# A change to a kernel

A Trainium2 kernel in raw Bass. Each change is traced through the code before it is run; then its result is given, and at the end why.

## The inputs

From the reference program:

~~~python
D_MODEL = 1024
BATCH = 1
SEQ = 256
DEPTH = 2
N_A_LAYERS = max(1, DEPTH // 2)
N_B_LAYERS = DEPTH - N_A_LAYERS
D_RNN = 1536
N_RNN_BLOCKS = 16
RNN_BLOCK = D_RNN // N_RNN_BLOCKS
CONV_WIDTH = 4
RGLRU_C = 8.0
D_FF = -(-8 * D_MODEL // (3 * 256)) * 256
N_HEADS = 16
N_KV_GROUPS = 4
HEADS_PER_GROUP = N_HEADS // N_KV_GROUPS
D_QK = 96
D_V = 64
ROPE_DIMS = D_QK // 4
ROPE_THETA = 500000.0
CMP_BLOCK = 32
CMP_STRIDE = 16
CMP_HIDDEN = 256
SEL_BLOCK = 64
SEL_TOPK = 8
WINDOW = 512
Q_BLOCK = 128
N_BRANCH = 3
EPS = 1e-6
N_MIXERS = 2
N_A = (DEPTH + 1) // N_MIXERS
N_B = DEPTH // N_MIXERS
S5_WIDTH = D_MODEL
S5_GROUP = 16
S5_GROUPS = S5_WIDTH // S5_GROUP
S5_STATE = 64
S5_CHUNK = 128
S5_DT_MIN = 1e-3
S5_DT_MAX = 1e-1
N_HEADS_2 = 8
HEAD_DIM = D_MODEL // N_HEADS_2
ATTN_WIDTH = N_HEADS_2 * HEAD_DIM
MOBA_BLOCK = 256
MOBA_TOPK = 3
ROT_DIM = HEAD_DIM // 4
D_FF_2 = 2816
MACARON_WEIGHT = 0.5
_drawn_inputs = setup_inputs
def setup_inputs(seed=0):
    out = dict(first_inputs(seed))
    for name, value in second_inputs(seed + 1).items():
        if name != "x":
            out[name + "_2"] = value
    return out
def setup_inputs(seed=0):
    import zlib
    import numpy as np
    out = dict(_drawn_inputs(seed))
    spreads = {}
    factors = {'norm_g': 3.683,
     'a_conv_b': 3.6,
     'a_b_ra': 8.0,
     'a_b_ix': 8.0,
     'kv_norm_g': 8.0,
     'cmp_pos_k': 8.0,
     'cmp_pos_v': 3.093,
     'b_gate_bias': 8.0,
     'ffn_norm_2': 3.506,
     'mix_norm_2': 5.904,
     's5_a_re_2': 8.0,
     's5_b_re_2': 2.892,
     's5_b_im_2': 2.913,
     's5_c_re_2': 2.963,
     's5_c_im_2': 2.906,
     'moba_q_norm_2': 8.0,
     'moba_k_norm_2': 8.0}
    for name, (base, spread) in spreads.items():
        noise = np.random.default_rng([zlib.crc32(name.encode()), seed]).standard_normal(out[name].shape)
        drawn = base * np.exp(spread * noise) if base else spread * noise
        out[name] = __import__('jax').numpy.asarray(drawn.astype(out[name].dtype))
    for name, factor in factors.items():
        out[name] = (out[name] * factor).astype(out[name].dtype)
    return out
~~~

## The kernel

This version passes the check below. Parts that the changes do not touch are left out, as marked.

~~~python
from contextlib import ExitStack
import numpy as np
import concourse.bass as bass
import concourse.mybir as mybir
ALU = mybir.AluOpType
ACT = mybir.ActivationFunctionType
AX = mybir.AxisListType
F32 = mybir.dt.float32
F32R = mybir.dt.float32r
I32 = mybir.dt.int32
P = 128
T = 256
# ... lines 13 to 19 left out
GT = 3
# ... lines 21 to 30 left out
SPLIT = 4
# ... lines 32 to 34 left out
NG = 4
CB = 32
CS = 16
NC = (T - CB) // CS + 1
NA_CMASK = 3 * T + P
NA_TAB = NA_CMASK + 2 * NC
MO_TAB = 3 * T + P
NA_V_BANKS = ((5, 6), (7, 3))
# ... lines 43 to 50 left out
NA_SMALL = NA_GATE + 48
ST = 32
CH = 64
# ... lines 54 to 76 left out
HALF = {"w8": 8 * P, "w22": 11 * P, "w12": 6 * P}
# ... lines 78 to 89 left out
        dict(kind="ffn", gain="ffn_11", scale=0.5),
    ]
# ... lines 92 to 98 stand in the diff
def number_phases(phases):
    units, at = [], {k: 0 for k in HALF}
    hg = extra = 0
    for n, ph in enumerate(phases):
        ph["u0"] = len(units)
# ... lines 104 to 116 left out
    for ph in phases:
# ... lines 118 to 120 left out
def two_blocks(nc, ins, out, phases):
    units = number_phases(phases)
    n_halves = 2 * len(units)
    with ExitStack() as ctx:
        def sem(name):
            return ctx.enter_context(nc.semaphore(name))
        base = (nc.sbuf_base + 31) // 32 * 32
        place = [base]
        def sb(name, shape, dt=F32, at=None):
            size = int(np.prod(shape[1:])) * 4
            size = (size + 31) // 32 * 32
            if at is None:
                at = place[0]
                place[0] += size
                assert place[0] <= nc.sbuf_usable_end, (name, place[0])
            return nc.alloc_sbuf_tensor_at(name, list(shape), dt, offset=at)
        class Region:
            def __init__(self, start, end):
                self.at, self.end = start, end
            def sb(self, name, shape, dt=F32):
                size = (int(np.prod(shape[1:])) * 4 + 31) // 32 * 32
                t = sb(name, shape, dt, at=self.at)
                self.at += size
                assert self.at <= self.end, (name, self.at - self.end)
                return t
# ... lines 146 to 169 left out
        region = (place[0], nc.sbuf_usable_end // 32 * 32)
# ... lines 171 to 178 left out
        bank = [nc.alloc_psum_tensor(f"bank{b}", [P, 512], F32) for b in range(8)]
# ... lines 180 to 183 left out
        half_used = sem("half_used")
# ... lines 185 to 211 left out
        for ph in phases:
# ... lines 213 to 223 left out
        def phase_of(kind):
            return next((ph for ph in phases if ph["kind"] == kind), None)
# ... lines 226 to 259 left out
        def rec_f(g):
            slot = GT * (g % 2)
            return xb[:, slot:slot + GT, 0:T]
        na = Region(*region)
        hq = na.sb("hq", [P, 2, KT, T], F32R)
# ... lines 265 to 288 stand in the diff
        na_tab = na.sb("na_tab", [P, NA_TAB])
        na_small = na.sb("na_small", [P, NA_SMALL])
        kc_s = na.sb("kc_s", [P, NG * 32])
        sc_rows = [[prob[2][:, i, :] for i in range(2)], [raw[i][:, HALF["w8"] * 2:HALF["w8"] * 2 + T] for i in range(2)]]
        hk_s = na.sb("hk_s", [P, 2, NG * NC])
# ... lines 294 to 317 left out
        tabs_in = sem("tabs_in")
        hqhi_made = sem("hqhi_made")
        hq_made = sem("hq_made")
# ... lines 321 to 328 stand in the diff
        logits_scaled = sem("logits_scaled")
        gate_turned = sem("gate_turned")
        cmp_done = sem("cmp_done")
# ... lines 332 to 337 stand in the diff
        turned = sem("turned")
# ... lines 339 to 368 left out
        for ph in phases:
# ... lines 370 to 374 left out
        class Attention:
# ... lines 376 to 387 left out
            def step(self, n):
# ... lines 389 to 409 left out
        for ph in phases:
# ... lines 411 to 512 left out
        def _(sp):
            def load(unit, it=0, row_step=0):
                kind, row = units[unit]
                size = 2 * HALF[kind]
                if unit >= RAW:
                    sp.wait_ge(lo_made, 2 * (unit - RAW) + 2 + 2 * row_step * it)
                src = ins[kind]
                if unit == 0:
                    half = size // 2
                    sp.dma_start(raw[0][:, 0:half], src[row, :, 0:half]).then_inc(first_half_in, 16)
                    sp.wait_ge(x_in[0], 16)
                    sp.dma_start(raw[0][:, half:size], src[row, :, half:size]).then_inc(raw_loaded[0], 16)
                    sp.wait_ge(x_in[1], 16)
                    return
                if row_step:
                    src = src[bass.ds(row + row_step * it, 1)].rearrange("a p n -> p (a n)")
                else:
# ... lines 530 to 539 stand in the diff
                if run >= 2 * BODY:
                    trips = run // BODY
                    with sp.Fori(0, trips) as it:
                        for j in range(BODY):
                            load(unit + j, it, BODY)
                    unit += BODY * trips
                else:
                    for j in range(run):
                        load(unit + j)
                    unit += run
                    if unit == RAW and phase_of("rglru"):
                        sp.dma_start(gate_w[:, :, :], ins["gate_w"]).then_inc(gate_w_in, 16)
        @block.gpsimd
        def _(pool):
# ... lines 554 to 629 left out
            def rglru_phase(ph):
                for g in range(4):
                    slot = GT * (g % 2)
# ... lines 633 to 648 left out
            class Turns:
# ... lines 650 to 662 left out
                def rotate(self, src, dst, at, landed):
# ... lines 664 to 671 left out
                    pool.tensor_tensor(self.turn[0:n2, :, :], src[0:n2, :, :], cos, ALU.mult).then_inc(turn_step, 1)
                    pool.wait_ge(turn_step, 2 * n + 2)
                    pool.tensor_tensor(dst[0:n2, :, :], self.turn[0:n2, :, :], buf[0:n2, :, :], ALU.add).then_inc(turned, 1)
                def run(self, items):
                    base = self.n_turns
                    at = [None] * len(items)
                    for i, (src, _, ready) in enumerate(items):
                        pool.wait_ge(*ready)
                        at[i] = self.swap(src, (turned, base + i - 1) if base + i >= 2 else None)
# ... lines 681 to 683 left out
            def nsa_phase(ph):
# ... lines 685 to 696 stand in the diff
                pool.memset(score_c[:, :, :, :], 0.0).then_inc(pads_zero, 1)
                turns = Turns("nsa", na_tab, 12, swap_s, turn_s)
# ... lines 699 to 705 stand in the diff
                    return q_s[:, 2 * v:2 * v + 2, :]
# ... lines 707 to 709 left out
                def join_queries(i):
                    pool.wait_ge(proj_read, base + 13 + 3 * i)
                    for p in range(3):
                        pool.dma_start(q_s[32 * p:32 * p + 32, 12 + 2 * i:14 + 2 * i, :],
                                       q_s[96:P, 6 * i + p:6 * i + p + 4:3, :]).then_inc(joined[2 + i], 16)
# ... lines 715 to 739 left out
            def own(instruction):
                small[0] += 1
                instruction.then_inc(pool_step, 1)
                pool.wait_ge(pool_step, small[0])
# ... lines 744 to 804 left out
        def _(act):
# ... lines 806 to 852 left out
            def project(ph, half0, per_tile):
                for m in range(KT):
                    for j in range(per_tile):
                        split_hi(half0 + m * per_tile + j + SPLIT)
                    if ph["tables"] and m == 5:
                        s5_table()
                    after_tile(ph, m)
# ... lines 860 to 953 left out
            def attention(att, at_step, behind_exps={}):
                def exps(n):
                    job, branch, group, b, keys = att.step(n)
# ... lines 957 to 966 left out
                def keep(n):
                    job, branch, group, b, keys = att.step(n)
# ... lines 969 to 994 left out
            def nsa_phase(ph):
# ... lines 996 to 1004 stand in the diff
                    else:
                        act.wait_ge(joined[2 + u - 6], 48)
                    act.activation(qr_s[0:96, 2 * u:2 * u + 2, :], q_s[0:96, 2 * u:2 * u + 2, :], ACT.Copy).then_inc(q_copied, 1)
                def rows_of_scores(part):
                    act.wait_ge(sc_rows_done, part + 1)
                    for i in range(2):
                        act.activation(sc_rows[part][i], bank[4][:, T * i:T * i + T], ACT.Copy).then_inc(sc_rows_kept, 1)
                def compressed_exps(part):
                    act.wait_ge(sc_ready, part + 1)
                    x = score_c[:, :, 8 * part:8 * part + 8, 0:NC]
                    act.activation(x, x, ACT.Exp).then_inc(sc_exp, 1)
                def compressed_probs(part):
# ... lines 1017 to 1059 stand in the diff
                for j in range(22):
                    split_hi(half0 + j + SPLIT)
# ... lines 1062 to 1176 left out
        def _(dve):
# ... lines 1178 to 1214 left out
            def project(ph, half0, per_tile, banks=(2, 3)):
                for m in range(KT):
                    half = half0 + m * per_tile
                    if per_tile == 2:
                        split_lo(half + SPLIT)
                    dve.wait_ge(half_used, half + per_tile)
                    add_to_h(ph, m, bank[banks[m % 2]])
                    split_lo(half + per_tile - 1 + SPLIT)
                    if ph["next"]:
                        make_hg_lo(ph["next"], ph["next_hg"], m)
                    if ph["prep"] is not None:
                        make_weights(ph, PAIRS + m)
# ... lines 1227 to 1342 left out
            def own(instruction):
                steps[0] += 1
                instruction.then_inc(dve_step, 1)
                dve.wait_ge(dve_step, steps[0])
# ... lines 1347 to 1485 left out
            def attention(att, at_step):
                def maxima(n):
                    job, branch, group, b, keys = att.step(n)
# ... lines 1489 to 1497 left out
                def factor(n):
                    job, branch, group, b, keys = att.step(n)
# ... lines 1500 to 1530 left out
            def nsa_phase(ph):
                half0 = 2 * ph["u0"]
                base = proj_n["nsa"]
                def blocks(dst, src, rows, col, groups, pos):
                    windows = src[rows].rearrange("p g (n j) -> p g n j", j=CS)
                    n_rows = rows.stop - rows.start
                    for part in range(2):
                        dve.tensor_tensor(
                            dst[rows, CS * part:CS * part + CS, col:col + groups * NC].rearrange("p j (g n) -> p j g n", g=groups),
# ... lines 1540 to 1550 stand in the diff
                    x, y, buf = q_s[0:24, 2 * u:2 * u + 2, :], qr_s[0:24, 2 * u:2 * u + 2, :], swap_s[n % 2][0:24, :, :]
                    cos, sin = (na_tab[0:24, a * T:(a + 1) * T][:, None, :].broadcast_to([24, 2, T]) for a in range(2))
                    dve.wait_ge(q_copied, n + 1)
                    dve.wait_ge(swapped[n % 2], 32 * (n // 2 + 3))
                    several([dve.tensor_tensor(y, x, cos, ALU.mult),
                             dve.tensor_tensor(buf, buf, sin, ALU.mult)])
                    dve.tensor_tensor(y, y, buf, ALU.add).then_inc(q_turned, 1)
# ... lines 1558 to 1570 left out
                def compressed_maxima(part):
# ... lines 1572 to 1576 left out
                    dve.tensor_tensor(x, x, top[:, :, :, None].broadcast_to([P, 2, 8, NC]), ALU.subtract).then_inc(sc_ready, 1)
                def compressed_probs(part):
# ... lines 1579 to 1586 left out
                    own(dve.tensor_tensor(den, den, g0, ALU.mult))
# ... lines 1588 to 1594 stand in the diff
                        invert_by_token("nsa")
                    if 2 <= j < 10:
                        dve.wait_ge(hqhi_made, j - 1)
                        dve.scalar_tensor_tensor(hq_lo[:, j - 2, :], h[:, j - 2, :], gain("norm_10", j - 2),
                                                 hq_hi[:, j - 2, :].bitcast(F32), ALU.mult, ALU.subtract).then_inc(hq_made, 1)
                    if j in (1, 2, 4, 6, 8, 10, 12, 14):
                        dve.wait_ge(half_used, half0 + j + 1)
                    if j == 1:
                        take(kc_raw[:, 0, :], bank[0][:, 0:T], rstd[:, :])
                        take(kc_raw[:, 1, :], bank[FIRST_BANK["nsa"]][:, T:2 * T], rstd[:, :]).then_inc(proj_read, 1)
                    if j == 2:
                        take(kc_raw[:, 2, :], bank[1][:, 0:T], rstd[:, :]).then_inc(proj_read, 1)
                    if j == 4:
                        take(vc_raw[:, :, :], two(bank[2][:, :]), twice(rstd)).then_inc(proj_read, 1)
                    if j in (6, 8, 10):
                        take(kk_s[:, j - 6:j - 4, :], two(bank[{6: 3, 8: 0, 10: 1}[j]][:, :]), twice(rstd)).then_inc(proj_read, 1)
                    if j in (12, 14):
                        dst, banks = (v_sel, v_win)[j // 2 - 6], NA_V_BANKS[j // 2 - 6]
                        for b in range(2):
                            dve.tensor_scalar(dst[:, b, :], bank[banks[b]][:, 0:T], rstd_tok[:, b:b + 1], None, ALU.mult)\
                               .then_inc(proj_read, 1)
# ... lines 1616 to 1642 stand in the diff
                        dve.tensor_copy(hk_s[:, :, :], turned_t[:, 0, :, 0:NG * NC]).then_inc(hid_kept, 1)
                        for m in range(2):
                            for e in range(2):
                                for a in range(2):
                                    at = 2 * NC * e + NC * a
# ... lines 1648 to 1654 stand in the diff
                                        bank[7][0:96, 0:NG * NC].rearrange("p (g n) -> p g n", g=NG)).then_inc(cmp_kept, 1)
                        dve.wait_ge(cmp_done, 2)
                        dve.wait_ge(pads_zero, 3)
                        for i in range(4):
# ... lines 1659 to 1682 stand in the diff
                    dve.wait_ge(half_used, half0 + 18 + 2 * u)
                    for b in range(2):
                        dve.tensor_scalar(v_s[:, b, T * u:T * u + T], bank[MO_V_BANKS[u][b]][:, 0:T], rstd_tok[:, b:b + 1],
                                          None, ALU.mult).then_inc(proj_read, 1)
                for j in range(22):
# ... lines 1688 to 1691 left out
                    if j < 16 and j % 2:
                        u = j // 2
                        dve.wait_ge(half_used, half0 + j + 1)
# ... lines 1695 to 1887 left out
        def _(pe):
            def three_passes(psum, w_hi_ap, w_lo_ap, x_hi_ap, x_lo_ap, first, last, **kw):
                pe.matmul(psum, w_hi_ap, x_hi_ap, start=first, stop=False, **kw)
                pe.matmul(psum, w_hi_ap, x_lo_ap, start=False, stop=False, **kw)
                return pe.matmul(psum, w_lo_ap, x_hi_ap, start=False, stop=last, **kw)
# ... lines 1893 to 1895 left out
            def weights(half, it=0):
                pe.wait_ge(lo_made, half + 1 + 2 * BODY * it)
                return w_hi[half % SPLIT], w_lo[half % SPLIT]
# ... lines 1899 to 1934 left out
            def project(ph, half0, halves, per_half, x, ready):
                for m in range(KT):
                    if m >= 2:
                        pe.wait_ge(h_written, h_count(ph["hw"], m - 2))
                    k = 0
                    for j in range(halves):
                        hi, lo = weights(half0 + m * halves + j)
                        for q in range(per_half):
                            if m == 0:
                                ready(k)
                            last = wide_passes(bank[2 + m % 2], hi[:, q * P:(q + 1) * P], lo[:, q * P:(q + 1) * P],
                                               x[:, :, k, :], k == 0, k == halves * per_half - 1)
                            k += 1
                        last.then_inc(half_used, 1)
# ... lines 1949 to 2018 left out
            def rglru_phase(ph):
# ... lines 2020 to 2035 left out
                def project_recurrence(ph, half0):
                    def part(m, ks, used=0):
                        for k in ks:
                            hi, lo = weights(half0 + 2 * m + k // 6)
# ... lines 2040 to 2074 left out
            def token_major(half, side, psum):
                hi, lo = weights(half)
# ... lines 2077 to 2086 left out
            def attention(att, score, pv, step_waits, after_scores, at_step):
                def scores(n):
                    job, branch, group, b, keys = att.step(n)
# ... lines 2090 to 2100 left out
                def turn(n):
                    job, branch, group, b, keys = att.step(n)
# ... lines 2103 to 2136 left out
            def nsa_phase(ph):
                half0 = 2 * ph["u0"]
                base = proj_n["nsa"]
                two_from_hg(half0, [bank[0][:, 0:T], bank[FIRST_BANK["nsa"]][:, T:2 * T]], ph["hg"])
                mean_square_by_token(ph["norm"])
                for j, b, c in ((2, 1, 0), (3, 2, 0), (4, 2, 1), (5, 3, 0), (6, 3, 1), (7, 0, 0), (8, 0, 1), (9, 1, 0), (10, 1, 1)):
                    if j in (7, 9):
                        pe.wait_ge(proj_read, base + 1 + (j == 9))
                    from_hg(half0 + j, bank[b][:, c * T:(c + 1) * T])
                for j in range(11, 15):
                    if j == 13:
                        pe.wait_ge(proj_read, base + 4)
                    token_major(half0 + j, (j - 11) % 2, [bank[i] for i in NA_V_BANKS[(j - 11) // 2]])
                pe.wait_ge(hq_made, KT)
                hi, lo = weights(half0 + 15)
                for k in range(KT):
# ... lines 2153 to 2185 stand in the diff
                    pe.wait_ge(joined[2 + part], 48)
                    for e in range(2):
# ... lines 2188 to 2200 left out
                def compressed_probs(part):
# ... lines 2202 to 2204 left out
                    for b in range(2):
                        for a in range(2):
                            g = 2 * part + a
                            last = pe.transpose(bank[6][:, P * (2 * b + a):P * (2 * b + a) + P],
# ... lines 2209 to 2217 stand in the diff
                    for k in range(KT):
# ... lines 2219 to 2239 stand in the diff
                                             start=m == 0, stop=m == 1)
                        last.then_inc(cmp_done, 1)
                        for g in range(NG):
                            for m in range(2):
                                last = pe.matmul(bank[6][:, 64 * g:64 * g + 64], hv_rep[:, m, g, :],
                                                 na_small[:, NA_W2V + 64 * m:NA_W2V + 64 * m + 64], start=m == 0, stop=m == 1)
# ... lines 2246 to 2257 left out
                def step_waits(n):
                    group = att.step(n)[2]
                    pe.wait_ge(q_turned, 4)
                    pe.wait_ge(turned, turn_n["nsa"] + (4 if group < 2 else 8))
                    if n < 4:
# ... lines 2263 to 2270 stand in the diff
                    compressed_rows(1)
                    compressed_probs(0)
                def turned_and_kept():
                    compressed_turn(1)
                    kept_compressed(0)
# ... lines 2276 to 2282 stand in the diff
                def mean_of_heads(u):
                    pe.wait_ge(qksq_made, u + 1)
# ... lines 2285 to 2299 left out
                def values(u):
# ... lines 2301 to 2341 left out
            def s5_phase(ph):
# ... lines 2343 to 2392 left out
                def gate_products(i, columns):
                    side, mp = divmod(i, 4)
                    hi, lo = weights(half0 + 8 + i)
# ... lines 2396 to 2475 left out
        part = w[:, 4 * 96 * g:4 * 96 * (g + 1)]
# ... lines 2477 to 2480 left out
def halves_of(units):
    return [half for u in units for half in np.split(u, 2, axis=1)]
# ... lines 2483 to 2485 left out
    return np.stack([units_8(gate), units_8(up)], axis=1).reshape(-1, P, 2 * KT * P)
# ... lines 2487 to 2489 left out
    tiles = []
# ... lines 2491 to 2497 left out
    return np.stack(tiles, axis=1)
# ... lines 2499 to 2506 left out
def shape_tables():
    masked = np.float32(-1e30)
    q = np.arange(P)
    causal = np.zeros((P, T), np.float32)
    causal[:, P:] = np.where(q[None, :] <= q[:, None], np.float32(0), masked)
    ident = np.eye(P, dtype=np.float32)
    ends = np.arange(NC) * CS + CB - 1
    blocks = [np.where(ends[None, :] <= (q + P * b)[:, None], np.float32(0), masked) for b in range(2)]
    na_tab = np.concatenate([rotary_table(P, 12), causal, ident, *blocks], axis=1).astype(np.float32)
    mo_tab = np.concatenate([rotary_table(P, 16), causal, ident], axis=1).astype(np.float32)
# ... lines 2517 to 2528 stand in the diff
    k_cmp, v_cmp, k_sel, v_sel, k_win, v_win = np.split(kv, np.cumsum([gk, gv, gk, gv, gk]), axis=1)
# ... lines 2530 to 2535 left out
    gate_half = np.concatenate([gates, np.zeros((P, KT * P - gates.shape[1]), gates.dtype)], axis=1)
    arrays = {
        "x": i["x"][0].T.reshape(KT, P, T).transpose(1, 0, 2),
        "w8": np.concatenate([
            units_8(w_in),
# ... lines 2541 to 2547 stand in the diff
            gate_up(*ffn_2[0]),
            units_8(i["s5_w_in_2"][0]), units_k_outer(i["s5_w_glu_2"][0]), units_8(i["s5_w_out_2"][0]),
            gate_up(*ffn_2[1]), gate_up(*ffn_2[2]),
            units_8(qkv[:, :2 * D]), units_moving(qkv[:, 2 * D:], T), units_8(i["moba_w_out_2"][0]),
# ... lines 2552 to 2557 stand in the diff
        "norm_00": i["norm_g"][0, 0], "norm_01": i["norm_g"][0, 1], "norm_10": i["norm_g"][1, 0],
# ... lines 2559 to 2586 left out
        return np.stack([block_pairs(a).reshape(KT, 4, P, 32).transpose(2, 0, 1, 3).reshape(P, KT, P) for a in (re, im)], axis=2)
    def by_row(re, im):
        rows = np.stack([block_pairs(a).reshape(KT, 4, P, 32).transpose(3, 0, 1, 2).reshape(32, KT, 4 * P) for a in (re, im)], axis=2)
# ... lines 2590 to 2594 left out
def kernel(**inputs):
# ... lines 2596 to 2599 left out
    ins = {k[3:]: nc.dram_tensor(k, v.shape, mybir.dt.from_np(v.dtype), kind="ExternalInput").ap()
# ... lines 2601 to 2605 left out
~~~

## The check

Each version is built for the chip and then run in the instruction-level simulator with its race detector on. The run must end, and the outputs must be finite and agree with the reference within bounds. A version can fail by a data race, a semaphore race, a deadlock, NaN or inf, wrong values, a read of memory that it has not written, or a refusal by the build. The simulator fills memory that was never written with NaN and refuses most reads of bytes that still belong to an earlier tile.

## Change 1, to the kernel above

~~~diff
--- before.py
+++ after.py
@@ -92,7 +92,7 @@
 UNITS = {
     "rglru": [("w8", 12), ("w12", 8)],
     "ffn": [("w8", 22), ("w22", 8)],
-    "nsa": [("w8", 26)],
+    "nsa": [("w8", 18)],
     "s5": [("w8", 12)],
     "moba": [("w8", 16)],
 }
@@ -265,24 +265,22 @@
         hq_hi, hq_lo = hq[:, 0], hq[:, 1]
         early = Region(na.at, region[1])
         blk_k = early.sb("blk_k", [P, CB, NG * NC])
-        blk_k_hi = early.sb("blk_k_hi", [P, CB, NG * NC], F32R)
-        blk_k_lo = early.sb("blk_k_lo", [P, CB, NG * NC], F32R)
-        blk_v = blk_k
-        blk_v_hi = early.sb("blk_v_hi", [P, CB, NG * NC], F32R)
-        blk_v_lo = early.sb("blk_v_lo", [P, CB, NG * NC], F32R)
+        blk_v = early.sb("blk_v", [P, CB // 2, NG * NC])
+        vc_other = early.sb("vc_other", [P, 2, T])
+        cmp_w = [early.sb(f"cmp_w{i}", [P, HALF["w8"]])[:, :] for i in range(5)]
         q_s = na.sb("q_s", [P, NH, T])
         qr_s = na.sb("qr_s", [P, NH, T])
         vc_s = na.sb("vc_s", [P, NG, 4, 64])
         na.at = max(na.at, early.at)
         early = Region(na.at, region[1])
-        over_raw = Region(early.at, region[1])
-        hid_t = over_raw.sb("hid_t", [NG * NC, 2, T])
-        gate_f = over_raw.sb("gate_f", [48, T])
+        hid_t, gate_f = vc_other[:, 0, :], vc_other[0:48, 1, :]
+        HID = (slice(0, NG * NC), slice(64, 64 + NG * NC))
         kc_raw = early.sb("kc_raw", [P, NG, T])
         vc_raw = early.sb("vc_raw", [P, 2, T])
         swap_s = [raw[i][:, UNIT_MAX - 2 * T:UNIT_MAX].rearrange("p (a t) -> p a t", a=2) for i in range(2)]
         turn_s = raw[2][:, UNIT_MAX - 2 * T:UNIT_MAX].rearrange("p (a t) -> p a t", a=2)
         prob = [na.sb(f"prob{i}", [P, 4, T]) for i in range(3)]
+        cmp_w += [prob[i].rearrange("p a t -> p (a t)") for i in (2, 0, 1)]
         kk_s = na.sb("kk_s", [P, 2 * NG, T])
         v_sel = na.sb("v_sel", [P, 2, NG * 64])
         v_win = na.sb("v_win", [P, 2, NG * 64])
@@ -321,8 +319,6 @@
         proj_read = sem("proj_read")
         pads_zero = sem("pads_zero")
         blk_made = sem("blk_made")
-        blkhi_made = sem("blkhi_made")
-        blklo_made = sem("blklo_made")
         cmp_gelu = sem("cmp_gelu")
         cmp_turned = sem("cmp_turned")
         hid_kept = sem("hid_kept")
@@ -332,6 +328,9 @@
         cmp_kept = sem("cmp_kept")
         q_copied = sem("q_copied")
         joined = [sem(f"joined{i}") for i in range(4)]
+        cmp_in = [sem(f"cmp_in{i}") for i in range(2)]
+        cmp_late = sem("cmp_late")
+        cmp_used = sem("cmp_used")
         q_turned = sem("q_turned")
         swapped = [sem(f"swapped{i}") for i in range(2)]
         turn_step = sem("turn_step")
@@ -530,10 +529,18 @@
                     src = src[row]
                 sp.dma_start(raw[unit % RAW][:, 0:size], src).then_inc(raw_loaded[unit % RAW], 16)
             sp.dma_start(vec[:, :], ins["vec"]).then_inc(consts_in, 16)
+            def load_last_compression():
+                for i in range(8, 12):
+                    sp.wait_ge(cmp_used, i - 7)
+                    sp.dma_start(cmp_w[i - 8], ins["cmp"][i]).then_inc(cmp_late, 16)
+            nsa = phase_of("nsa")
+            stop = nsa["u0"] + 12 if nsa else None
             unit = 0
             while unit < len(units):
+                if unit == stop:
+                    load_last_compression()
                 run = 1
-                while unit + run < len(units) and units[unit + run][0] == units[unit][0]:
+                while unit + run < len(units) and units[unit + run][0] == units[unit][0] and unit + run != stop:
                     run += 1
                 if unit < RAW:
                     run = min(run, RAW)
@@ -685,12 +692,26 @@
                 load_tables(ph)
                 half0 = 2 * ph["u0"]
                 base = proj_n["nsa"]
+                def load_compression(i):
+                    pool.wait_ge(half_used, half0 + i)
+                    pool.dma_start(cmp_w[i], ins["cmp"][i]).then_inc(cmp_in[i // 4], 16)
+                for i in range(3):
+                    load_compression(i)
                 pool.wait_ge(proj_read, base + 2)
                 for p in range(3):
                     pool.dma_start(kc_raw[32 * p:32 * p + 32, 3, :], kc_raw[96:P, p, :]).then_inc(joined[0], 16)
+                for i in range(3, 5):
+                    load_compression(i)
+                pool.wait_ge(proj_read, base + 3)
+                for e in range(2):
+                    pool.dma_start(vc_other[64 * e:64 * e + 64, :, :], vc_raw[64 - 64 * e:P - 64 * e, :, :]).then_inc(joined[0], 16)
+                load_compression(5)
                 pool.wait_ge(proj_read, base + 6)
                 for p in range(3):
                     pool.dma_start(kk_s[32 * p:32 * p + 32, 6:8, :], kk_s[96:P, p:p + 4:3, :]).then_inc(joined[1], 16)
+                for i in range(6, 8):
+                    pool.wait_ge(blk_made, 2 + 8 * (i - 6))
+                    load_compression(i)
                 pool.wait_ge(tabs_in, 32)
                 pool.wait_ge(half_used, half0 + 15)
                 pool.memset(hv_rep[:, :, :, :], 0.0).then_inc(pads_zero, 1)
@@ -699,7 +720,7 @@
                 keys = [kk_s[:, 2 * i:2 * i + 2, :] for i in range(4)]
                 turns.run([(keys[0], keys[0], (proj_read, base + 4)), (keys[1], keys[1], (proj_read, base + 5)),
                            (keys[2], keys[2], (proj_read, base + 6)), (keys[3], keys[3], (joined[1], 48))])
-                pool.wait_ge(half_used, half0 + 32)
+                pool.wait_ge(cmp_used, 12)
                 pool.memset(vc_s[:, :, :, :], 0.0).then_inc(pads_zero, 1)
                 turned0 = turn_n["nsa"]
                 def query(v):
@@ -996,9 +1017,6 @@
                 half0 = 2 * ph["u0"]
                 base = proj_n["nsa"]
                 att = Attention("nsa")
-                def hi_of_blocks(dst, src, made):
-                    act.wait_ge(blk_made, made)
-                    act.activation(dst[:, :, :], src[:, :, :], ACT.Copy).then_inc(blkhi_made, 1)
                 def copy_queries(u):
                     if u < 6:
                         act.wait_ge(proj_read, base + 11 + u)
@@ -1017,43 +1035,39 @@
                     act.wait_ge(pc_turned, part + 1)
                     act.activation(prob_c[:, :, 2 * part:2 * part + 2, :], bank[6][:, :].rearrange("p (b g q) -> p b g q", b=2, g=2),
                                    ACT.Copy).then_inc(pc_kept, 1)
-                for j in range(42):
+                for j in range(26):
                     split_hi(half0 + j + SPLIT)
                     if j == 1:
                         root(ph["norm"])
                         root_by_token("nsa")
                     if 2 <= j < 10:
                         act.activation(hq_hi[:, j - 2, :], h[:, j - 2, :], ACT.Copy, scale=gain("norm_10", j - 2)).then_inc(hqhi_made, 1)
-                    if j == 8:
-                        hi_of_blocks(blk_k_hi, blk_k, 2)
-                    if j == 11:
-                        hi_of_blocks(blk_v_hi, blk_v, 6)
                     if j == 13:
                         keep_mask(att, 2)
-                    if j == 31:
-                        for side in range(2):
-                            act.wait_ge(half_used, half0 + 24 + 8 * side)
-                            act.activation(hid_t[:, side, :], bank[side][0:NG * NC, 0:T], ACT.Gelu_apprx_tanh).then_inc(cmp_gelu, 1)
-                    if j == 34:
+                    if j == 15:
+                        for side in (1, 0):
+                            act.wait_ge(cmp_used, 12 - 4 * side)
+                            act.activation(hid_t[HID[side], :], bank[side][HID[side], 0:T], ACT.Gelu_apprx_tanh).then_inc(cmp_gelu, 1)
+                    if j == 18:
                         act.wait_ge(gate_lin, 2)
                         act.activation(gates_s[:, :, :], gates_s[:, :, :], ACT.Sigmoid).then_inc(gates_made, 1)
-                    if j >= 32 and j % 2:
-                        copy_queries((j - 32) // 2)
-                    if j == 38:
+                    if j >= 16 and j % 2:
+                        copy_queries((j - 16) // 2)
+                    if j == 22:
                         copy_queries(6)
-                    if j == 40:
+                    if j == 24:
                         rows_of_scores(0)
-                    if j == 41:
+                    if j == 25:
                         compressed_exps(0)
                 def last_weights():
-                    for j in (42, 43):
+                    for j in (26, 27):
                         split_hi(half0 + j + SPLIT)
                 def last_rows():
                     rows_of_scores(1)
                     copy_queries(7)
                 attention(att, {1: lambda: copy_queries(5), 2: last_rows, 7: lambda: compressed_exps(1), 9: lambda: compressed_probs(1)},
                           {1: last_weights, 2: lambda: compressed_probs(0)})
-                project(ph, half0 + 44, 1)
+                project(ph, half0 + 28, 1)
             def moba_phase(ph):
                 half0 = 2 * ph["u0"]
                 att = Attention("moba")
@@ -1540,11 +1554,19 @@
                             windows[:, :, part:part + NC, :].rearrange("p g n j -> p j g n"),
                             pos[rows, CS * part:CS * part + CS][:, :, None, None].broadcast_to([n_rows, CS, groups, NC]), ALU.add)\
                            .then_inc(blk_made, 1)
-                def lo_of_blocks(dst, src, hi, n):
-                    dve.wait_ge(blkhi_made, n)
-                    dve.tensor_tensor(dst[:, :, :], src[:, :, :], hi[:, :, :].bitcast(F32), ALU.subtract).then_inc(blklo_made, 1)
+                def pairs_of_blocks():
+                    for step in range(2):
+                        rows = slice(64 * step, 64 * step + 64)
+                        for e in range(2):
+                            windows = (vc_raw if e == step else vc_other)[rows].rearrange("p g (n j) -> p g n j", j=CS)
+                            for part in range(2):
+                                dve.tensor_tensor(
+                                    blk_v[rows, 8 * part:8 * part + 8, 2 * NC * e:2 * NC * e + 2 * NC].rearrange("p j (g n) -> p j g n", g=2),
+                                    windows[:, :, part:part + NC, step:CS:2].rearrange("p g n j -> p j g n"),
+                                    na_small[rows, CB + CS * part + step:CB + CS * part + CS:2][:, :, None, None].broadcast_to([64, 8, 2, NC]),
+                                    ALU.add).then_inc(blk_made, 1)
                 def keep_queries(u):
-                    dve.wait_ge(half_used, half0 + 32 + 2 * u + 2)
+                    dve.wait_ge(half_used, half0 + 16 + 2 * u + 2)
                     dve.scalar_tensor_tensor(q_s[:, 2 * u:2 * u + 2, :], two(bank[NA_Q_BANKS[u]][:, :]), 96.0 ** -0.5,
                                              twice(rstd), ALU.mult, ALU.mult).then_inc(proj_read, 1)
                 def turn_queries(u, n):
@@ -1588,7 +1610,7 @@
                     dve.tensor_tensor(x, x, den[:, :, :, None].broadcast_to([P, 2, 8, NC]), ALU.mult).then_inc(pc_made, 1)
                 spills_done(dve, len(PREP_TILES[0]))
                 own(dve.memset(kc_raw[96:P, 3, :], 0.0))
-                for j in range(42):
+                for j in range(26):
                     split_lo(half0 + j + SPLIT)
                     if j == 1:
                         invert(ph["norm"])
@@ -1616,27 +1638,20 @@
                     if j == 7:
                         dve.wait_ge(tabs_in, 32)
                         dve.wait_ge(proj_read, base + 2)
-                        dve.wait_ge(joined[0], 48)
+                        dve.wait_ge(joined[0], 80)
                         blocks(blk_k, kc_raw, slice(0, P), 0, NG, na_small[:, 0:CB])
                     if j == 9:
-                        dve.wait_ge(blklo_made, 1)
                         dve.wait_ge(proj_read, base + 3)
-                        own(dve.memset(blk_v[:, :, :], 0.0))
-                        for e in range(2):
-                            blocks(blk_v, vc_raw, slice(64 * e, 64 * e + 64), 2 * NC * e, 2, na_small[:, CB:2 * CB])
-                    if j == 8:
-                        lo_of_blocks(blk_k_lo, blk_k, blk_k_hi, 1)
-                    if j == 11:
-                        lo_of_blocks(blk_v_lo, blk_v, blk_v_hi, 2)
+                        pairs_of_blocks()
                     if j == 15:
                         dve.wait_ge(half_used, half0 + 16)
                         dve.tensor_tensor(gate_f[:, :], bank[4][0:48, 0:T], rstd[0:48, :], ALU.mult).then_inc(logits_scaled, 1)
-                    if j == 19:
+                    if j == 15:
                         for b in range(2):
                             dve.wait_ge(gate_turned, 1)
                             dve.tensor_tensor(gates_s[:, b, :], bank[4][:, T + 64 * b:T + 64 * b + 48], na_small[:, NA_GATE:NA_GATE + 48],
                                               ALU.add).then_inc(gate_lin, 1)
-                    if j == 34:
+                    if j == 18:
                         dve.wait_ge(cmp_turned, 1)
                         dve.wait_ge(pads_zero, 1)
                         turned_t = bank[5][:, 0:4 * 64].rearrange("p (s m n) -> p s m n", s=2, m=2)
@@ -1648,7 +1663,7 @@
                                     dve.tensor_copy(hv_rep[:, m, 2 * a + e, :].rearrange("p (i n) -> p i n", i=4)[:, :, 0:NC],
                                                     turned_t[:, 1, m, at:at + NC][:, None, :].broadcast_to([P, 4, NC]))\
                                        .then_inc(hid_kept, 1)
-                    if j == 36:
+                    if j == 20:
                         dve.wait_ge(cmp_done, 1)
                         own(dve.memset(kc_s[0:96, :], 0.0))
                         dve.tensor_copy(kc_s[0:96, :].rearrange("p (g n) -> p g n", g=NG)[:, :, 0:NC],
@@ -1659,24 +1674,24 @@
                             rows = slice(32 * i, 32 * i + 32)
                             dve.tensor_copy(vc_s[rows, :, i, :], bank[6][rows, 0:NG * 64].rearrange("p (g v) -> p g v", g=NG))\
                                .then_inc(cmp_kept, 1)
-                    if j >= 32 and j % 2:
-                        keep_queries((j - 32) // 2)
-                    if j in (35, 37, 39):
-                        turn_queries((j - 35) // 2, (j - 35) // 2)
-                    if j == 40:
+                    if j >= 16 and j % 2:
+                        keep_queries((j - 16) // 2)
+                    if j in (19, 21, 23):
+                        turn_queries((j - 19) // 2, (j - 19) // 2)
+                    if j == 24:
                         turn_queries(6, 3)
-                    if j == 41:
+                    if j == 25:
                         masked_scores(0)
                         compressed_maxima(0)
                 def last_weights():
-                    for j in (42, 43):
+                    for j in (26, 27):
                         split_lo(half0 + j + SPLIT)
                 def last_queries():
                     keep_queries(5)
                     compressed_probs(0)
                 attention(Attention("nsa"), {0: last_queries, 2: last_weights,
                                              3: lambda: masked_scores(1), 6: lambda: compressed_maxima(1), 8: lambda: compressed_probs(1)})
-                project(ph, half0 + 44, 1)
+                project(ph, half0 + 28, 1)
             def moba_phase(ph):
                 half0 = 2 * ph["u0"]
                 def keep_values(u):
@@ -2153,33 +2168,33 @@
                     last = three_passes(bank[4][0:48, 0:T], hi[:, 48 * k:48 * k + 48], lo[:, 48 * k:48 * k + 48],
                                         hq_hi[:, k, :], hq_lo[:, k, :], k == 0, k == KT - 1)
                 last.then_inc(half_used, 1)
-                for j in range(16, 24):
-                    hi, lo = weights(half0 + j)
-                    if j == 16:
-                        pe.wait_ge(proj_read, base + 10)
-                        pe.wait_ge(tabs_in, 32)
-                        pe.wait_ge(blklo_made, 1)
+                pe.wait_ge(proj_read, base + 10)
+                pe.wait_ge(tabs_in, 32)
+                pe.wait_ge(blk_made, 10)
+                def key_product(i, q):
+                    tok = 4 * i + q
+                    slot = 2 * i if i < 4 else i - 4
+                    return pe.matmul(bank[0][HID[0], 0:T], blk_k[0:96, tok, :], cmp_w[slot][0:96, T * q:T * q + T], start=tok == 0, stop=tok == CB - 1)
+                def value_product(i, q):
+                    pair = 4 * i + q
+                    return pe.matmul(bank[1][HID[1], 0:T], blk_v[:, pair, :], cmp_w[2 * i + 1][:, T * q:T * q + T], start=pair == 0, stop=pair == CB // 2 - 1)
+                for i in range(4):
+                    pe.wait_ge(cmp_in[i // 2], 64)
                     for q in range(4):
-                        tok = 4 * (j - 16) + q
-                        w = slice(T * q, T * q + T)
-                        last = three_passes(bank[0][0:NG * NC, 0:T], blk_k_hi[0:96, tok, :], blk_k_lo[0:96, tok, :], hi[0:96, w], lo[0:96, w],
-                                            tok == 0, tok == CB - 1)
-                    last.then_inc(half_used, 1)
-                    if j == 18:
+                        keys = key_product(i, q)
+                        values = value_product(i, q)
+                    keys.then_inc(cmp_used, 1)
+                    values.then_inc(cmp_used, 1)
+                    if i == 1:
                         pe.wait_ge(logits_scaled, 1)
                         for b in range(2):
                             last = pe.transpose(bank[4][:, T + 64 * b:T + 64 * b + 48], gate_f[:, P * b:P * b + P], na_tab[0:48, 3 * T:3 * T + 48])
                         last.then_inc(gate_turned, 1)
-                for j in range(24, 32):
-                    hi, lo = weights(half0 + j)
-                    if j == 24:
-                        pe.wait_ge(blklo_made, 2)
+                pe.wait_ge(cmp_late, 64)
+                for i in range(4, 8):
                     for q in range(4):
-                        tok = 4 * (j - 24) + q
-                        w = slice(T * q, T * q + T)
-                        last = three_passes(bank[1][0:NG * NC, 0:T], blk_v_hi[:, tok, :], blk_v_lo[:, tok, :], hi[:, w], lo[:, w],
-                                            tok == 0, tok == CB - 1)
-                    last.then_inc(half_used, 1)
+                        last = key_product(i, q)
+                    last.then_inc(cmp_used, 1)
                 def compressed_rows(part):
                     pe.wait_ge(cmp_kept, 5)
                     pe.wait_ge(proj_read, base + 13 + 3 * part)
@@ -2209,9 +2224,7 @@
                                                 score_c[:, b, 4 * g:4 * g + 4, :].rearrange("p h n -> p (h n)"), na_tab[:, 3 * T:3 * T + P])
                     last.then_inc(pc_turned, 1)
                 def query_half(j):
-                    u = (j - 32) // 2
-                    if j in (36, 40):
-                        pe.wait_ge(cmp_gelu, (j - 32) // 4)
+                    u = (j - 16) // 2
                     if j % 2 == 0 and u in NA_Q_FREED:
                         pe.wait_ge(proj_read, base + 11 + NA_Q_FREED[u])
                     hi, lo = weights(half0 + j)
@@ -2219,21 +2232,21 @@
                         last = three_passes(bank[NA_Q_BANKS[u]][:, j % 2 * T:(j % 2 + 1) * T], hi[:, P * k:P * k + P], lo[:, P * k:P * k + P],
                                             hq_hi[:, k, :], hq_lo[:, k, :], k == 0, k == KT - 1)
                     last.then_inc(half_used, 1)
-                for j in range(32, 42):
+                for j in range(16, 26):
                     query_half(j)
-                    if j == 39:
+                    if j == 23:
                         compressed_rows(0)
-                    if j == 40:
+                    if j == 24:
                         compressed_turn(0)
-                    if j == 34:
+                    if j == 18:
                         pe.wait_ge(cmp_gelu, 2)
                         for side in range(2):
                             for m in range(2):
                                 at = 64 * (2 * side + m)
-                                last = pe.transpose(bank[5][:, at:at + NG * NC], hid_t[:, side, P * m:P * m + P],
-                                                    na_tab[0:NG * NC, 3 * T:3 * T + NG * NC])
+                                last = pe.transpose(bank[5][:, at:at + NG * NC], hid_t[HID[side], P * m:P * m + P],
+                                                    na_tab[HID[side], 3 * T + HID[side].start:3 * T + HID[side].stop])
                         last.then_inc(cmp_turned, 1)
-                    if j == 36:
+                    if j == 20:
                         pe.wait_ge(hid_kept, 9)
                         for m in range(2):
                             last = pe.matmul(bank[7][0:96, 0:NG * NC], na_small[:, NA_W2K + 96 * m:NA_W2K + 96 * m + 96], hk_s[:, m, :],
@@ -2263,8 +2276,8 @@
                         pe.wait_ge(mask_kept, 1)
                         pe.wait_ge(proj_read, base + 13 + n)
                 def last_queries():
-                    query_half(42)
-                    query_half(43)
+                    query_half(26)
+                    query_half(27)
                 def kept_compressed(part):
                     pe.wait_ge(pc_kept, part + 1)
                 def rows_and_probs():
@@ -2276,7 +2289,7 @@
                 attention(att, score, pv, step_waits, last_queries,
                           {1: rows_and_probs, 2: turned_and_kept,
                            4: lambda: pe.wait_ge(sc_read, 8), 9: lambda: compressed_probs(1), 10: lambda: kept_compressed(1)})
-                project(ph, half0 + 44, 1, 8, hq,
+                project(ph, half0 + 28, 1, 8, hq,
                         lambda k: pe.wait_ge(o_made, job_n["nsa"] + 2 * (k // 2) + 2))
             def moba_phase(ph):
                 half0 = 2 * ph["u0"]
@@ -2517,12 +2530,12 @@
     return na_tab, mo_tab
 def rows_padded(a, rows=P):
     return np.concatenate([a, np.zeros((rows - a.shape[0],) + a.shape[1:], a.dtype)])
-def compression(w, dims, copies):
-    w = w.reshape(4, 8, dims, T).transpose(0, 2, 1, 3)
-    w = np.concatenate([w] * copies, axis=1)
-    if w.shape[1] < P:
-        w = np.concatenate([w, np.zeros((4, P - w.shape[1], 8, T), w.dtype)], axis=1)
-    return w.reshape(4, P, 8 * T)
+def compression_halves(w_k, w_v):
+    w_k = rows_padded(w_k.reshape(CB, 96, T).transpose(1, 0, 2))
+    w_v = w_v.reshape(CB // 2, P, T).transpose(1, 0, 2)
+    keys = [w_k[:, 4 * i:4 * i + 4].reshape(P, 4 * T) for i in range(8)]
+    values = [w_v[:, 4 * i:4 * i + 4].reshape(P, 4 * T) for i in range(4)]
+    return np.stack([half for pair in zip(keys, values) for half in pair] + keys[4:])
 def lay_out(i):
     gk, gv = NG * 96, NG * 64
     kv = i["kv_w"]
@@ -2541,7 +2554,6 @@
             gate_up(*ffn_gu[0]),
             paired([*four_heads(k_cmp), *halves_of(units_8(v_cmp)), *four_heads(k_sel), *four_heads(k_win),
                     *halves_of(units_moving(v_sel, T)), *halves_of(units_moving(v_win, T)), gate_half,
-                    *halves_of(compression(i["cmp_w1_k"], 96, 1)), *halves_of(compression(i["cmp_w1_v"], 64, 2)),
                     *four_heads(w_q[:, :NH * 96])]),
             units_8(i["b_w_o"][0]),
             gate_up(*ffn_gu[1]),
@@ -2552,6 +2564,7 @@
             gate_up(*ffn_2[3])]),
         "w22": np.concatenate([units_k(w) for w in [*i["ffn_w_down"], *i["ffn_w_down_2"].reshape(4, FF, D)]]),
         "w12": units_k(i["a_w_out"][0]),
+        "cmp": compression_halves(i["cmp_w1_k"], i["cmp_w1_v"]),
         "gate_w": block_diagonal([i["a_w_ra"][0], i["a_w_ix"][0]]),
     }
     vectors = {
~~~

### Trace

1. Hunks in order.
- `UNITS`: nsa 26 to 18 units, so 52 to 36 halves.
- Layout: `blk_*_hi/lo` go; `blk_v` has 16 rows; new `vc_other`; `cmp_w[0..4]`, with `cmp_w[5..7]` = `prob[2]`, `prob[0]`, `prob[1]`; `hid_t` and `gate_f` move into `vc_other`.
- Semaphores: `blkhi_made`, `blklo_made` out; `cmp_in` x2, `cmp_late`, `cmp_used` in.
- SP: four late loads at unit `u0+12`.
- Pool: eight loads, a half-swapping copy, `joined[0]` now 80; `vc_s` memset waits on `cmp_used`.
- ACT: block splits gone, Gelu at j 15, indices down 16.
- DVE: `pairs_of_blocks`, gates at j 15.
- PE: interleaved F32 products in banks 0 and 1, transposes from partitions 0 and 64; two `cmp_gelu` waits removed.
- Host: `compression_halves`, array `cmp`.

2. Half counts. Paired list: 3+2+3+3+2+2+1 = 16 halves, then 12 query halves = 28, then 8 output halves = 36 = 2*18. `project(ph, half0 + 28, ...)` agrees on all three engines.

3. Space. NC = 15, so NG*NC = 60. Early bytes from `hq`'s end: `blk_k` 0..7680, `blk_v` ..11520, `vc_other` ..13568, `cmp_w0` ..17664, `cmp_w1` ..21760, `cmp_w2` ..25856, `cmp_w3` ..29952, `cmp_w4` ..34048. The other view: `q_s` 0..16384, `qr_s` ..32768, `vc_s` ..36864. The maximum is 36864, where it was 38400, so what follows moves down and the space shrinks.

4. Host order against slots. `zip(keys, values)` stops at four pairs: k0 v0 k1 v1 k2 v2 k3 v3, then k4..k7; 12 entries of [128, 1024]. `key_product` uses slot 2i (0,2,4,6), values 2i+1 (1,3,5,7), and late keys i-4 (0..3). Late load i=8 fills `cmp_w[0]` with k4, and i=11 fills `cmp_w[3]` with k7. All match.

5. Value pairs. Weight row 64*step+d of pair p is token 2p+step. `pairs_of_blocks` with part 1, step 1, j=7 reads window offset 15 of window n+1, token 31, into pair 15. Does the column group agree? For e == step it reads `vc_raw` rows 64e; otherwise `vc_other` rows 64*step, which the copy filled from `vc_raw[64 - 64 * e:P - 64 * e]`, the other e. Correct. Columns 0..59 are written on both row halves, so dropping the memset leaves no hole. Position rows 64..127 carried the same v positions for e=1 before. Inputs and output all start at 64*step, so no quadrants differ.

6. `blk_made`: keys give 2, pairs 2*2*2 = 8, total 10. PE waits for 10. Pool load 6 waits for 2 and overwrites `kc_raw` (`prob[0]`); load 7 waits for 10 and overwrites `vc_raw` (`prob[1]`). Are the copies out of those buffers finished? DVE waits `joined[0], 80` (3*16 + 2*16) before the first block, so `blk_made` carries that too. Load 5 goes to `prob[2]`, beyond both.

7. `cmp_in`: loads 0..3 bring `cmp_in[0]` to 64, loads 4..7 `cmp_in[1]` to 64; PE waits `cmp_in[i // 2], 64`, the full sum, as the Trainium skill's rule on DMA semaphores wants. SP overwrites slots 0..3 after `cmp_used` 1..4: 1 is keys 0 (slot 0), 2 is values 0 (slot 1), 3 and 4 are slots 2 and 3. `cmp_late` is waited at 64, its whole sum.

8. Can this lock up? SP stops at unit u0+12 with halves through 23 issued. PE after half 15 needs `proj_read` base+10: 1, 2, 3, 4, 5, 6, then 8 and 10 from DVE j 12 and 14. DVE j 14 needs only half 14 used. Pool needs DVE through j 10. PE then raises `cmp_used` to 4, SP issues, PE reaches 12, and ACT j 15 proceeds. At j 15 ACT has split half 19, which was loaded before the stop. DVE j 15 waits `gate_turned`; PE sends it at i=1 after `logits_scaled`, which DVE raises earlier in the same j. PE at 18 waits `cmp_gelu` 2, DVE j 18 waits `cmp_turned`, PE at 20 waits `hid_kept` 9. No cycle. A run also cannot cross `stop`, so `unit == stop` is hit exactly once.

9. Gelu reads. Side 1 waits 8: four key and four value increments, and the last is values i=3. Side 0 waits 12. `hid_t` overwrites `vc_other`, whose DVE readers precede `blk_made` 10. `gate_f` is written after DVE's wait for `half_used` half0+16, which PE raises only behind its `lo_made` wait for half 15, a count DVE raises after those readers.

10. Reuse by queries. `keep_queries(0)` waits half0+18, raised by PE after every product in program order; the skill states that matmuls complete in that order. So `q_s` and `qr_s` writes follow all reads of `blk_*` and `cmp_w`. `q_s` heads 12..13 (12288..14336) cover part of `hid_t` and `gate_f`; their join waits base+13, from half 21, later than the transposes at 18. `keep_queries(5)` is later still. The `vc_s` memset overlaps `cmp_w4`; `cmp_used` 12 covers it.

11. Removed `cmp_gelu` waits at old 36 and 40: the wait for 2 at half 18 precedes half 20 on PE, so banks 0 and 1 remain guarded from there. Query half 16 may now run before DVE reads bank 4 for the gates. Do queries 0 and 1 touch bank 4? `NA_Q_BANKS` is left out, so this stays unproved; from `compressed_rows` on, bank 4 waits for `cmp_kept` 5, after that read.

12. Legality. Products are F32 by F32 with 256 columns, outputs at partitions 0..59 and 64..123, starts 0 and 64, in separate banks, so neither `start` clears the other. The side-1 transpose takes `hid_t` and identity from partition 64, at diagonal block 64..123, correct.

13. Those side-0 and side-1 transposes are from row tiles 0 and 64, both into bank 5, with no wait between. The skill says different row tiles must not write one bank at the same time. Both are on PE's queue, whose matmuls the skill has completing in order, but starts can overlap. This is a genuine hazard on silicon. Whether the check orders them by the queue is not shown, and the written bytes are disjoint columns.

14. First writes into the region: pool load 0 waits `half_used` half0 after `load_tables(ph)`. DVE also has `spills_done` before its first write; whether `load_tables` waits likewise is left out.

15. Weighing. Counts, slots, values and lock-up order all close. The riskiest new access is the late overwrite of `cmp_w[0..3]`, closed by `sp.wait_ge(cmp_used, i - 7)`. What remains is the bank 5 row-tile pair, then the bank 4 question and the unseen spill guard; any of them would be a race. A pass is the forecast.

Verdict before the run: it passes the check (chance of passing: 68 in 100).

### Result

The version failed with a data race.

~~~text
PsumBankConflict: PSUM bank conflict (core 0): PE WRITE(bank5) and the earlier PE WRITE(bank5) both use PSUM bank 5, partitions 0-31, and nothing orders them: the earlier instruction is PE instruction #2794 and engine PE is only synchronized with PE instructions through #2720. PSUM collision: two Tensor Engine matmuls from different row tiles (stationary operands at SBUF partitions 0 and 64, tiling mode 64x128) write the same PSUM bank quadrant (partitions 0-127 and 0-127) without ordering. The PE array runs different row tiles of one tiling mode concurrently; on trn2 this is NRT error 1004 (PSUM_COLLISION) at 4 or more fp32 columns per matmul and silently wrong sums at 1-2 columns.
Prior Instruction I-10296 :  PE Matmult out=[dt.float32@bank5_set+64:[[512, 128], [1, 60]]] in=[dt.float32@na_tab_123_set+768:[[926, 60], [1, 60]], dt.float32@vc_other_106_set+128:[[512, 60], [1, 128]]] start_tensor_calc=True stop_tensor_calc=True is_transpose=True tile_size=(64, 128) tile_position=(0, 0) 
Current Instruction I-10297 :  PE Matmult out=[dt.float32@bank5_set+128:[[512, 128], [1, 60]]] in=[dt.float32@na_tab_123_set+60096:[[926, 60], [1, 60]], dt.float32@vc_other_106_set+32768:[[512, 60], [1, 128]]] start_tensor_calc=True stop_tensor_calc=True is_transpose=True tile_size=(64, 128) tile_position=(64, 0) 
~~~

## Trying a fix

Step 13 found this: I-10296 is side 0 (m=1, `bank5+64`, row tile 0), I-10297 side 1 (m=0, `bank5+128`, row tile 64), unordered at PE #2794 against #2720. `HID[1]` starting at 64 set it off. Side 1 needs a completion wait on side 0, and DVE a count of 2.

~~~diff
--- before.py
+++ after.py
@@ -1653,5 +1653,5 @@
                                               ALU.add).then_inc(gate_lin, 1)
                     if j == 18:
-                        dve.wait_ge(cmp_turned, 1)
+                        dve.wait_ge(cmp_turned, 2)
                         dve.wait_ge(pads_zero, 1)
                         turned_t = bank[5][:, 0:4 * 64].rearrange("p (s m n) -> p s m n", s=2, m=2)
@@ -2246,5 +2246,6 @@
                                 last = pe.transpose(bank[5][:, at:at + NG * NC], hid_t[HID[side], P * m:P * m + P],
                                                     na_tab[HID[side], 3 * T + HID[side].start:3 * T + HID[side].stop])
-                        last.then_inc(cmp_turned, 1)
+                            last.then_inc(cmp_turned, 1)
+                            pe.wait_ge(cmp_turned, side + 1)
                     if j == 20:
                         pe.wait_ge(hid_kept, 9)
~~~

The increment sits on side 0's second transpose, and PE waits for it before side 1 starts, so the two row tiles no longer meet in bank 5. `cmp_turned` now totals 2, which DVE awaits; PE's waits depend only on its own earlier transposes, so no cycle appears. No space changes. The main risk is a second fault after half 18, in the moved query halves or the reuse of `cmp_w`, which the stopped run could not show. Chance of passing: 82 in 100.

The patched version passed the check.

The run confirms that a completion wait between the sides cures the fault. DVE's count of 2 follows from the code, which now raises `cmp_turned` once for each side; no other count was run. The patched version was not run on a chip. The wait after side 1 is more order than needed: it also holds PE until side 1 has finished, before half 19. What is given up is the overlap of the two sides' transposes. Bank 5 stays shared, and no part of the change is undone.

## Why change 1 failed

The deciding rule is on the Trainium skill's PSUM page: different row tiles of one tiling mode may not write one bank × quadrant at once, and keeping them apart is left to software. Queue order does not prevent it, and disjoint columns do not help.

Before the change both sides lay at partitions `0:NG * NC`, one row tile, so queue order was enough. Each transpose writes 60 fp32 columns, so a chip would likely raise the collision error.

The trace in hindsight. Step 13 reached the exact pair and rightly called it a hazard on silicon whose starts can overlap. It then left the finding open: "Whether the check orders them by the queue is not shown, and the written bytes are disjoint columns". Both statements are true, but neither removes the hazard. The false judgements are in step 15: it calls the late overwrite of `cmp_w[0..3]` the riskiest new access, though that access was guarded and the bank 5 pair was not, and it forecasts a pass.

Row tiles can run concurrently even when they complete in order. The printed facts sufficed: starts 0 and 64 from `HID`, one `bank[5]`, 60 columns, and no wait inside the loop.

Step 12 judged the same transposes by operand position and diagonal block, which was correct but incomplete. The bank 4 question of step 11 and the spill guard of step 14 rest on left-out lines; the repair touches neither, and the passing run of the patched version reported nothing there.

To carry over. When a change moves a TensorE operand of 64 or fewer rows to another start partition, check which PSUM bank each row tile writes: two row tiles of one tiling mode need a completion wait or an explicit drain between their writes to the same bank × quadrant, or different banks or quadrants, even at disjoint columns on one queue.
